# A change to a kernel

A Trainium2 kernel in raw Bass. Each change is traced through the code before it is run; then its result is given, and at the end why.

## The inputs

From the reference program:

~~~python
D_MODEL = 1024
BATCH = 1
SEQ = 512
DEPTH = 1
D_MIX = D_MODEL
ATTN_HEAD_DIM = 64
ATTN_HEADS = (D_MIX // 2) // ATTN_HEAD_DIM
ATTN_KV_HEADS = 2
ATTN_WIDTH = ATTN_HEADS * ATTN_HEAD_DIM
ATTN_KV_WIDTH = ATTN_KV_HEADS * ATTN_HEAD_DIM
WINDOW = 128
BLOCK = 128
ROPE_THETA = 10000.0
GLA_HEADS = 4
GLA_WIDTH = D_MIX - ATTN_WIDTH
GLA_DV = GLA_WIDTH // GLA_HEADS
GLA_DK = GLA_DV // 2
GLA_QK_WIDTH = GLA_HEADS * GLA_DK
GLA_GATE_RANK = 16
GLA_GATE_TAU = 16.0
GLA_CHUNK = 64
D_FF = 2816
PLE_DIM = 256
EPS = 1e-6
IN_SIZES = (ATTN_WIDTH, ATTN_KV_WIDTH, ATTN_KV_WIDTH,
            GLA_QK_WIDTH, GLA_QK_WIDTH, GLA_WIDTH, GLA_GATE_RANK, GLA_WIDTH)
D_IN = sum(IN_SIZES)
DEPTH_2 = 2
MEM_LEN = 256
BLOCK_Q = 128
CONV_W = 3
CONV_CH = D_MODEL // 2
DIFF_HEADS = 4
DIFF_HEAD_DIM = 64
DIFF_V_DIM = 2 * DIFF_HEAD_DIM
DIFF_QK = DIFF_HEADS * 2 * DIFF_HEAD_DIM
DIFF_WIDTH = DIFF_HEADS * DIFF_V_DIM
EVEN_IN = 3 * CONV_CH + 2 * DIFF_QK + DIFF_WIDTH
SB_HEADS = 16
def setup_inputs(seed=0):
    out = dict(first_inputs(seed))
    for name, value in second_inputs(seed + 1).items():
        if name != "x":
            out[name + "_2"] = value
    return out
def setup_inputs(seed=0):
    import zlib
    import numpy as np
    out = dict(_drawn_inputs(seed))
    spreads = {}
    factors = {'q_norm': 8.0,
     'k_norm': 7.386,
     'attn_sinks': 8.0,
     'ple_gate_norm': 4.704,
     'norm_xattn_2': 8.0,
     'norm_mem_2': 8.0,
     'norm_ffn_2': 3.997,
     'even_q_gain_2': 7.149,
     'even_k_gain_2': 7.4,
     'even_subln_2': 6.174,
     'x_q_gain_2': 8.0,
     'x_k_gain_2': 8.0}
    for name, (base, spread) in spreads.items():
        noise = np.random.default_rng([zlib.crc32(name.encode()), seed]).standard_normal(out[name].shape)
        drawn = base * np.exp(spread * noise) if base else spread * noise
        out[name] = __import__('jax').numpy.asarray(drawn.astype(out[name].dtype))
    for name, factor in factors.items():
        out[name] = (out[name] * factor).astype(out[name].dtype)
    return out
~~~

## The kernel

This version passes the check below. Parts that the changes do not touch are left out, as marked.

~~~python
from contextlib import ExitStack
import concourse.bass as bass
import numpy as np
from concourse import mybir
P = 128
SEQ = 512
D = 1024
KT = D // P
DFF = 2816
FT = DFF // P
EPS = 1e-6
NEG = -1e30
TILES = 16
SLAB = TILES * P
NB = SEQ // P
MEM = 256
# ... lines 17 to 21 left out
GROUPS = [8, 8, 6]
DOWN = KT // 2
MLP_SLABS = sum(GROUPS) + DOWN * len(GROUPS)
MIX1_SLABS = 10
MIX1_FIRST = 6
EVEN_SLABS = 12
EVEN_FIRST = 6
# ... lines 29 to 31 left out
AT_MIX1 = AT_MLP1 + MLP_SLABS
AT_MLP2 = AT_MIX1 + MIX1_SLABS + DOWN
AT_PLE = AT_MLP2 + MLP_SLABS
AT_EVEN = AT_PLE + 1 + DOWN
# ... lines 36 to 44 left out
OFF = [0, 4 * P, 7 * P, 9 * P]
# ... lines 46 to 49 left out
CROSS_ITEMS = [(h, half) for h in range(4) for half in range(2)]
STICK_ITEMS = 16 * NB
STICK_DEPTH = 4
SOFTPLUS_LINEAR = 30.0
Z_BANKS = [4, 5, 6, 7, 0, 1]
OP_SLIDE = 2 * KT
# ... lines 56 to 61 stand in the diff
        out[name] = at
# ... lines 63 to 73 left out
    def done(self, sem):
        k = sem.name
        self.n[k] = self.n.get(k, 0) + 1
        self.eng.wait_ge(sem, self.i * self.per.get(k, 0) + self.n[k])
# ... lines 78 to 85 left out
def build(nc, wstream, gains, conv_w, lam_in, base, rope, later, gla_masks, alibi, gate_up,
          x_in, p_in, mem_in, out):
    ctx = ExitStack()
    with ctx:
        def sb(name, shape, dt=FP32, scope=ctx):
            return scope.enter_context(nc.sbuf_tensor(name, shape, dt))
        def sem(name):
            return ctx.enter_context(nc.semaphore(name))
# ... lines 94 to 97 left out
        op_hi = sb("op_hi", [P, KT, SEQ], FP32R)
        op_lo = sb("op_lo", [P, KT, SEQ], FP32R)
# ... lines 100 to 104 left out
        ident, ones, halves = cbase[:, 0, :], cbase[:, 1, :], cbase[:, 2, :]
# ... lines 106 to 112 stand in the diff
        sums = sb("sums", [P, SEQ])
# ... lines 114 to 116 left out
        def gcol(name, k=0, n=1):
            return g_sb[:, GAIN[name] + k:GAIN[name] + k + n]
# ... lines 119 to 135 left out
                m1_q = sb("m1_q", [P, 4, SEQ], FP32, t)
# ... lines 137 to 153 left out
                gl_end = sb("gl_end", [P, 2, NB], FP32, t)
# ... lines 155 to 160 stand in the diff
            ev_k = sb("ev_k", [P, 4, SEQ], FP32, s)
# ... lines 162 to 184 left out
        ps = ctx.enter_context(nc.psum_tensor("ps", [P, 8, SEQ], FP32))
# ... lines 186 to 188 left out
        slab_done = sem("slab_done")
        acc_free = sem("acc_free")
# ... lines 191 to 196 stand in the diff
        scaled_ready = sem("scaled_ready")
# ... lines 198 to 200 left out
        xsq_ready = sem("xsq_ready")
        xsq_used = sem("xsq_used")
        sums_summed = sem("sums_summed")
        rs_x_ready = sem("rs_x_ready")
        tile_ready = sem("tile_ready")
        sq_ready = sem("sq_ready")
        sq_summed = sem("sq_summed")
        rs_ready = sem("rs_ready")
        rs_used = sem("rs_used")
        v_step = sem("v_step")
        a_step = sem("a_step")
        s_ready = sem("s_ready")
        m_ready = sem("m_ready")
        e_ready = sem("e_ready")
# ... lines 215 to 220 left out
        slide_copied = sem("slide_copied")
# ... lines 222 to 239 left out
        emb_done = sem("emb_done")
# ... lines 241 to 257 left out
        aux = {k: sem("landed_" + k) for k in
# ... lines 259 to 264 stand in the diff
            if AT_EVEN + EVEN_FIRST <= c < AT_EVEN + EVEN_SLABS:
                return 2
            return 2 * (c % 2)
        def acc(c, j):
            return ps[:, pair_of(c) + j, :]
        def acc_rows(c):
            b = pair_of(c)
            return ps[:, b:b + 2, :].rearrange("p b (r n) -> p (b r) n", r=2)
# ... lines 273 to 327 left out
        def _(pe):
            n = {"op": 0, "h": 0, "sq": 0, "job": 0, "rot": 0, "it": 0, "xsq": 0, "norm": 0}
            mm_ = nc.tensor.matmul
            def start_slab(c, off=0):
# ... lines 332 to 338 stand in the diff
                        pe.wait_ge(wait[0], wait[1] + (k + 1))
                    for j in range(2):
                        o, w = acc(c, j)[:, 0:cols], slice((j * kt + k) * P, (j * kt + k + 1) * P)
# ... lines 342 to 347 stand in the diff
                wh = w_hi[:, c % 4, :].rearrange("p (k n) -> p k n", k=KT)
                wl = w_lo[:, c % 4, :].rearrange("p (k n) -> p k n", k=KT)
                for r in range(rows // P):
                    o = acc_rows(c)[:, r, :]
                    for k in range(KT):
                        xh, xl = hi[:, k, r * P:(r + 1) * P], lo[:, k, r * P:(r + 1) * P]
                        mm_(o, xh, wh[:, k, :], start=(k == 0), stop=False)
# ... lines 355 to 363 stand in the diff
                        start=(k == 0), stop=(k == tiles - 1)).then_inc(sq_summed, 1)
                    n["sq"] += 1
                n["job"] += 1
            def sum_rows(cols=SEQ, columns=True):
                n["xsq"] += KT
                pe.wait_ge(xsq_used, n["xsq"])
                if n["norm"]:
                    pe.wait_ge(rs_x_ready, n["norm"])
                if n["job"]:
                    pe.wait_ge(rs_ready, n["job"])
                mm = mm_(ps[:, SS, 0:cols], ones, sums[:, 0:cols], start=True, stop=True)
                if columns:
                    for b in range(cols // P):
                        mm = mm_(ps[:, 5, b:b + 1], sums[:, b * P:(b + 1) * P], ones[:, 0:1],
                                 start=True, stop=True)
                mm.then_inc(sums_summed, 1)
                n["norm"] += 1
            def mlp(at):
                def up(c, off=0, wait=None):
                    to_features(c, off, wait=wait)
                def down(c, size, off, h):
                    for d in range(DOWN):
                        to_features(c + d, off, h_hi, h_lo, size, wait=(h_ready, h) if d == 0 else None)
                up(at, wait=(op_ready, n["op"]))
                sum_rows(columns=False)
                with pe.Fori(0, 2) as i:
                    for f in range(1, 8):
                        up(at + f, 12 * i)
                    down(at + 8, 8, 12 * i, 8 * i + n["h"])
                    up(at + 12, 12 * i)
                for f in range(1, GROUPS[2]):
                    up(at + 24 + f)
                down(at + 24 + GROUPS[2], GROUPS[2], 0, n["h"] + 16)
                n["op"] += KT
# ... lines 398 to 428 stand in the diff
                pe.wait_ge(rs_used, n["job"])
                pe.wait_ge(acc_free, slabs + 2)
# ... lines 431 to 477 left out
            to_features(c + 4)
            rotate(m1_k[:], job + 4)
# ... lines 480 to 485 stand in the diff
            n["op"] += KT
            def slide_scores(i, t, b):
                lo = max(b - 1, 0) * P
                w = (b + 1) * P - lo
# ... lines 490 to 500 stand in the diff
                w = 2 if b else 1
                if b == 0 and t >= 1:
                    pe.wait_ge(slide_copied, t)
# ... lines 504 to 511 left out
            pe.wait_ge(ident_ready, 1)
# ... lines 513 to 519 stand in the diff
                    pe.wait_ge(gl_qk_ready, l)
# ... lines 521 to 577 left out
            for o in range(KT):
                if o >= 2:
                    pe.wait_ge(tile_ready, TILES_PLE + o - 1)
                for k in range(2):
                    w = slice((o * 2 + k) * P, (o * 2 + k + 1) * P)
                    mm_(acc(c, o % 2), w_hi[:, c % 4, w], pl_hi[:, k, :], start=(k == 0), stop=False)
# ... lines 584 to 592 stand in the diff
                if d == 0:
                    sum_rows()
# ... lines 595 to 608 left out
            def diff_out(it, h, b):
                if b == 0 and h >= 1:
                    pe.wait_ge(tile_ready, TILES_DIFF + h)
                for a in range(b + 1):
                    mm = mm_(ps[:, 1, b * P:(b + 1) * P], ev_v[:, a, h * P:(h + 1) * P],
# ... lines 614 to 621 stand in the diff
                sum_squares(1)
            project(AT_EVEN + EVEN_SLABS)
            def cross(at, layer):
                keys, values = KEYS(at), 2 - KEYS(at)
                def out_bank(h, d):
                    return values + 1 if d == 0 else (keys + 1 if h < 3 else values)
                def project_keys(h):
# ... lines 629 to 632 left out
                    for k in range(KT):
                        if h == 0:
                            pe.wait_ge(mem_ready, KT * layer + k + 1)
                        for j in range(2):
# ... lines 637 to 640 left out
                                skip_group_check=True)
# ... lines 642 to 653 stand in the diff
                            mm_(o, xh, wh[:, k, :], start=(k == 0), stop=False)
                            mm_(o, xl, wh[:, k, :], start=False, stop=False)
                            mm = mm_(o, xh, wl[:, k, :], start=False, stop=(k == KT - 1))
                    mm.then_inc(slab_done, 1)
                for d in range(4):
# ... lines 659 to 673 stand in the diff
                        h, half = CROSS_ITEMS[i]
                        if half == 0:
                            pe.wait_ge(rs_used, n["job"])
                        if i >= 2:
                            pe.wait_ge(e_ready, i0 + i - 1)
# ... lines 679 to 757 left out
            N = STICK_ITEMS
# ... lines 759 to 767 left out
            mlp(AT_CONV1)
# ... lines 769 to 775 stand in the diff
                    return
                act.wait_ge(w_landed[c % 2], 16 * half + 16 * (c // 2 + 1))
                if c >= 4:
                    act.wait_ge(slab_done, off + (c - 3))
                elif c == 3:
                    act.wait_ge(slab_done, off + 1)
                f_(w_hi[:, c % 4, :], w_raw[:, c % 2, :], ACT.Copy).then_inc(w_hi_ready, 1)
# ... lines 783 to 791 left out
            def square_made(src, slab=None):
                if slab is not None:
                    act.wait_ge(acc_free, slab + 3)
                else:
# ... lines 796 to 809 stand in the diff
                    act.wait_ge(xsq_used, n["xsq"] - 1)
                f_(sq[:, n["xsq"] % 2, 0:src.shape[1]], src, ACT.Square).then_inc(xsq_ready, 1)
                n["xsq"] += 1
            def norm_x(name, at, early, update=None):
                def high_part(k):
                    f_(op_hi[:, k, :], x[:, k, :], ACT.Copy, scale=gcol(name, k)).then_inc(op_hi_ready, 1)
                def updated(k):
                    if at:
                        act.wait_ge(acc_free, at - DOWN + k // 2 + 3)
                    else:
# ... lines 820 to 834 stand in the diff
                for k in range(KT - 2, KT):
                    square_sum(x[:, k, :])
            def inverse_rms_x(row=rs_x, columns=rs_col[:, 0:NB]):
                n["norm"] += 1
                act.wait_ge(sums_summed, n["norm"])
                pairs = [(row[:], ps[:, SS, 0:row.shape[1]])]
                if columns is not None:
                    pairs.append((columns, ps[:, 5, 0:columns.shape[1]]))
                for dst, src in pairs:
                    f_(dst, src, ACT.Ln, bias=gcol("eps"), scale=1.0 / D).then_inc(a_step, 1)
                    done(a_step)
                for dst, _ in pairs:
                    ins = f_(dst, dst, ACT.Exp, scale=-0.5)
                ins.then_inc(rs_x_ready, 1)
# ... lines 849 to 900 left out
            def attention(N, exps, copies, c, between):
                i0 = n["it"]
                for i in range(N + 1):
                    if i < N:
# ... lines 905 to 912 stand in the diff
            act.wait_ge(gains_landed, 16)
            norm_x("ffn1", 0, True)
# ... lines 915 to 948 left out
            f_(sp, sp, ACT.Ln, bias=1.0).then_inc(soft_ready, 1)
            def slide_exps(it, i):
                t, b = SLIDE_ITEMS[i]
# ... lines 952 to 958 stand in the diff
            act.wait_ge(op_ready, OP_SLIDE + 4)
# ... lines 960 to 976 left out
            mlp(AT_MLP2)
# ... lines 978 to 986 stand in the diff
                    f_(pl_g[:, j, :], pl_g[:, j, :], ACT.Sigmoid).then_inc(gated, 1)
            for d in range(DOWN - 1):
# ... lines 989 to 1010 left out
            f_(stat[:, 12:14], stat[:, 12:14], ACT.Exp).then_inc(lam_exps, 1)
            act.wait_ge(bias_ready, 1)
# ... lines 1013 to 1019 stand in the diff
            for d in range(DOWN):
                high(AT_EVEN + EVEN_SLABS + d + 3)
            def cross(at, layer):
# ... lines 1023 to 1026 left out
                act.wait_ge(aux[f"mem{layer}"], 16)
                for k in range(KT):
                    if layer == 0:
# ... lines 1030 to 1042 stand in the diff
                        square_made(cr_k[:, 2 * h + k, :], at + 4 + 2 * h)
# ... lines 1044 to 1080 left out
            N = STICK_ITEMS
# ... lines 1082 to 1111 left out
        def _(dve):
            mine = Signals(dve)
            done = mine.done
            n = {"op": 0, "job": 0, "it": 0, "rot": 0, "h": 0, "taps": 0, "tile": 0, "xsq": 0,
                 "x_op": 0, "norm": 0}
            v = nc.vector
            def cut(src, hi, lo, signal):
                v.tensor_copy(hi, src).then_inc(v_step, 1)
                done(v_step)
                v.tensor_tensor(lo, src, hi.bitcast(FP32), ALU.subtract).then_inc(signal, 1)
                done(signal)
            def operand(k, src):
                cut(src, op_hi[:, k, :], op_lo[:, k, :], op_ready)
# ... lines 1125 to 1131 stand in the diff
                    n["job"] += 1
                else:
                    ins.then_inc(v_step, 1)
                    done(v_step)
            def low_part(name, k):
                n["x_op"] += 1
                n["op"] += 1
                dve.wait_ge(op_hi_ready, n["x_op"])
                v.scalar_tensor_tensor(op_lo[:, k, :], x[:, k, :], gcol(name, k), op_hi[:, k, :].bitcast(FP32),
                                       ALU.mult, ALU.subtract).then_inc(op_ready, 1)
                done(op_ready)
            def add_squares(k, cols=SEQ):
                src = sq[:, n["xsq"] % 2, 0:cols]
                n["xsq"] += 1
                dve.wait_ge(xsq_ready, n["xsq"])
                if k == 0:
                    v.tensor_copy(sums[:, 0:cols], src).then_inc(xsq_used, 1)
# ... lines 1149 to 1161 stand in the diff
            def use_rs_x():
                n["norm"] += 1
                dve.wait_ge(rs_x_ready, n["norm"])
            def rs_rows(rows, n_cols, c0=0):
                return rs_col[:, c0:c0 + rows].unsqueeze(2).to_broadcast([P, rows, n_cols])
            def head_norm(tiles, gains_, cols=SEQ):
                for i, (tile, g) in enumerate(zip(tiles, gains_)):
                    apply(tile, tile, g, cols, last=(i == len(tiles) - 1))
            def onto_x(c, d, off=0, half=1.0):
                dve.wait_ge(slab_done, off + (c + 1))
                for j in range(2):
                    ins = v.scalar_tensor_tensor(x[:, 2 * d + j, :], acc(c, j), half, x[:, 2 * d + j, :],
                                                 ALU.mult, ALU.add)
                    if j:
                        ins.then_inc(acc_free, 1)
                        done(acc_free)
                    else:
                        ins.then_inc(v_step, 1)
                        done(v_step)
            def keep(c, dsts, scale=None):
                dve.wait_ge(slab_done, c + 1)
                for j, dst in enumerate(dsts):
# ... lines 1184 to 1186 left out
                    else:
                        ins = v.scalar_tensor_tensor(dst, acc(c, j), scale, rs_x[:], ALU.mult, ALU.mult)
# ... lines 1189 to 1191 left out
                    else:
                        ins.then_inc(v_step, 1)
                        done(v_step)
            def keep_rows(c, dst, cols=256):
# ... lines 1196 to 1210 stand in the diff
                        v.tensor_tensor(u_buf[:, 0, :], acc(c, 0), rs_x[:], ALU.mult).then_inc(scaled_ready, 1)
                        done(scaled_ready)
                        v.tensor_tensor(u_buf[:, 1, :], acc(c, 1), rs_x[:], ALU.mult).then_inc(acc_free, 1)
# ... lines 1214 to 1253 left out
                for f in range(1, GROUPS[2]):
# ... lines 1255 to 1261 stand in the diff
                mx, negm = stat[:, st:st + 2], stat[:, st + 2:st + 4]
# ... lines 1263 to 1270 left out
            def probabilities(it, s, width, sinks=False, lam=None):
# ... lines 1272 to 1285 left out
                else:
                    v.tensor_scalar(r[:, 1:2], r[:, 1:2], lam, None, ALU.mult).then_inc(v_step, 1)
                    done(v_step)
                    v.tensor_scalar(a, a, r[:, 0:1], None, ALU.mult).then_inc(v_step, 1)
# ... lines 1290 to 1296 stand in the diff
                        maxs(i0 + i, i)
                    if 1 <= i <= N:
# ... lines 1299 to 1313 stand in the diff
            cos, sin = m1_c[:, 0:SEQ], m1_c[:, SEQ:2 * SEQ]
# ... lines 1315 to 1366 left out
            def slide_between(k):
                if k < 2:
                    keep(c + 6 + k, [m1_gog[:, 2 * k, :], m1_gog[:, 2 * k + 1, :]])
                elif k == 2:
# ... lines 1371 to 1389 stand in the diff
                                       gl_e[:], ALU.mult)
            def gl_decays(l):
                half, size = 1 << (l - 1), 1 << l
# ... lines 1393 to 1405 left out
            def gl_masked(l):
                for bp in range(2):
                    dve.wait_ge(gl_p_ready, 2 * l + bp + 1)
                    if l >= 1:
                        dve.wait_ge(gl_pv_done, 2 * (l - 1) + bp + 1)
                    raw = ps[:, 4 + 2 * bp:6 + 2 * bp, :].rearrange("p c (a n) -> p (c a) n", n=P)
                    v.tensor_tensor(gl_a[:, bp, :, :], raw, spread(gl_mask[:, l, :], 8),
                                    ALU.mult).then_inc(gl_a_ready, 1)
                    done(gl_a_ready)
# ... lines 1415 to 1418 left out
            dve.wait_ge(gl_p_ready, 2 * (LEVELS + 1))
            blocks = b_flat.rearrange("p (a n) -> p a n", n=P)
# ... lines 1421 to 1426 stand in the diff
            v.tensor_tensor(gl_e[:].rearrange("p (a n) -> p a n", n=P), ends.to_broadcast([P, 2 * NB, P]),
                            blocks, ALU.subtract).then_inc(gl_e_ready, 1)
            done(gl_e_ready)
            dve.wait_ge(gl_x_ready, LEVELS + 2)
            gl_mul(gl_k, m1_gk).then_inc(gl_qk_ready, 1)
# ... lines 1432 to 1438 stand in the diff
            done(gl_s_ready)
            for b in range(2, NB):
                dve.wait_ge(gl_s_ready, b - 1)
                for t in range(2):
                    ins = v.scalar_tensor_tensor(gl_state[:, b, t, :], gl_state[:, b - 1, t, :],
# ... lines 1444 to 1459 left out
            for h in range(4):
# ... lines 1461 to 1464 left out
                operand(4 + h, tmp[:])
            update_and_norm(AT_MIX1 + MIX1_SLABS, "ffn2")
# ... lines 1467 to 1482 stand in the diff
                dve.wait_ge(slab_done, c + 1)
                for j in range(2):
                    v.tensor_tensor(pl_g[:, j, :], acc(c, j), rs_x[:], ALU.mult).then_inc(gate_scaled, 1)
# ... lines 1486 to 1491 stand in the diff
                    ins = v.tensor_tensor(x[:, k, :], x[:, k, :], tmp[:], ALU.add)
                    if j:
                        ins.then_inc(acc_free, 1)
# ... lines 1495 to 1558 left out
            v.tensor_scalar(stat[:, 15:16], gcol("subln"), 1.0 - LAM0, None, ALU.mult).then_inc(v_step, 1)
            done(v_step)
# ... lines 1561 to 1571 stand in the diff
                    dve.wait_ge(pv_ready, it + 1)
                    v.tensor_copy(ev_q[:, h, :], ps[:, 1, :]).then_inc(tile_ready, 1)
                    done(tile_ready)
# ... lines 1575 to 1581 stand in the diff
                operand(4 + h, tmp[:])
            update_and_norm(AT_EVEN + EVEN_SLABS, "x0")
            def cross(at, layer):
# ... lines 1585 to 1606 left out
                def norm_keys(h):
                    head_norm([cr_k[:, 2 * h + k, :] for k in range(2)], [gcol(f"xk{layer}", k) for k in range(2)],
                              MEM)
# ... lines 1610 to 1615 left out
                if layer == 0:
# ... lines 1617 to 1624 stand in the diff
                    if i < N:
# ... lines 1626 to 1662 left out
            N = STICK_ITEMS
# ... lines 1664 to 1703 left out
    kt = w.shape[0] // P
# ... lines 1705 to 1730 left out
    for size in GROUPS:
# ... lines 1732 to 1754 left out
        size, half = 1 << l, 1 << (l - 1)
# ... lines 1756 to 1769 left out
    slabs = _mlp(i["ffn1_w_gate"][0], i["ffn1_w_up"][0], i["ffn1_w_down"][0])
# ... lines 1771 to 1798 left out
    cols = {
        "ffn1": bp(i["ffn1_norm"][0]), "mix": bp(i["mix_norm"][0]), "ffn2": bp(i["ffn2_norm"][0]),
        "ple_gate": bp(i["ple_gate_norm"][0]), "ple": bp(i["ple_norm"][0]),
        "q": bp(twice(i["q_norm"][0])), "k": bp(twice(i["k_norm"][0])), "gate_b": bp(i["gla_b_gate"][0]),
        "gla_out": bp(i["gla_out_norm"][0]), "eq": bp(twice(i["even_q_gain_2"][0])),
        "ek": bp(twice(i["even_k_gain_2"][0])), "subln": bp(i["even_subln_2"][0]),
# ... lines 1805 to 1841 left out
~~~

## The check

Each version is built for the chip and then run in the instruction-level simulator with its race detector on. The run must end, and the outputs must be finite and agree with the reference within bounds. A version can fail by a data race, a semaphore race, a deadlock, NaN or inf, wrong values, a read of memory that it has not written, or a refusal by the build. The simulator fills memory that was never written with NaN and refuses most reads of bytes that still belong to an earlier tile. The race detector takes semaphore waits and drains, with what follows from them, as order. Queue order serves between TensorE's matmuls and transposes, except in the row-tile case below; on another engine it does not order a compute instruction's write after an earlier compute instruction's read, whatever the distance. It also counts as data races, when nothing orders them, two engines on one PSUM bank and 32-partition quadrant, reads included; two matmuls from different row tiles of one tiling mode into one bank and quadrant; and two Pool instructions in which different Q7 cores both read or both write the same 16 partitions, the cores being counted from each operand's start partition. A wait on an engine's compute instruction covers its earlier compute instructions. Most reads of SBUF or PSUM bytes last written under another tensor's name are refused, padding included.

## Change 1, to the kernel above

~~~diff
--- before.py
+++ after.py
@@ -56,6 +56,13 @@
 TILES_PLE = 4
 TILES_DIFF = TILES_PLE + KT - 1
 LEVELS = 7
+def spread_quarters(slabs, steps):
+    at = {}
+    for q in range(4 * slabs):
+        at.setdefault(q * steps // (4 * slabs), []).append(q)
+    return at, {i: q // 4 for i, qs in at.items() for q in qs if q % 4 == 3}
+SLIDE_QUARTERS, SLIDE_ENDS = spread_quarters(MIX1_SLABS - MIX1_FIRST, 14)
+DIFF_QUARTERS, DIFF_ENDS = spread_quarters(EVEN_SLABS - EVEN_FIRST, 14)
 def column_map(sizes):
     at, out = 0, {}
     for name, n in sizes:
@@ -106,7 +113,7 @@
         g_sb = sb("g_sb", [P, GAINS])
         stat = sb("stat", [P, 32])
         sq = sb("sq", [P, 2, SEQ])
-        rs = sb("rs", [P, SEQ])
+        rs = sb("rs", [P, 2, SEQ])
         rs_x = sb("rs_x", [P, SEQ])
         rs_mem = sb("rs_mem", [P, MEM])
         rs_col = sb("rs_col", [P, 8])
@@ -155,6 +162,7 @@
         with ExitStack() as s:
             pl_e = sb("pl_e", [P, KT, SEQ], FP32, s)
             pl_g = sb("pl_g", [P, 2, SEQ], FP32, s)
+            rs_emb = sb("rs_emb", [P, SEQ], FP32, s)
         with ExitStack() as s:
             ev_y = sb("ev_y", [P, 4, SEQ], FP32, s)
             ev_q = sb("ev_q", [P, 4, SEQ], FP32, s)
@@ -191,6 +199,7 @@
         x_landed = [sem(f"x_landed{q}") for q in range(4)]
         base_landed = sem("base_landed")
         gains_landed = sem("gains_landed")
+        op_used = sem("op_used")
         op_hi_ready = sem("op_hi_ready")
         op_ready = sem("op_ready")
         h_ready = sem("h_ready")
@@ -259,6 +268,7 @@
                ["m1_c", "gup", "gl_mask", "p", "bias", "lam", "mem0", "mem1", "taps0", "taps1", "od_mask"]}
         out_written = sem("out_written")
         SS = 4
+        JOB_BANKS = [4, 7]
         def pair_of(c):
             if AT_MIX1 + MIX1_FIRST <= c < AT_MIX1 + MIX1_SLABS:
                 return 0
@@ -332,7 +342,7 @@
                 pe.wait_ge(w_ready, off + (c + 1))
                 same = pair_of(c) == pair_of(c - 1)
                 pe.wait_ge(acc_free, off + (c + (2 if same else 1)))
-            def to_features(c, off=0, hi=op_hi, lo=op_lo, kt=KT, cols=SEQ, wait=None):
+            def to_features(c, off=0, hi=op_hi, lo=op_lo, kt=KT, cols=SEQ, wait=None, last=False):
                 start_slab(c, off)
                 for k in range(kt):
                     if wait is not None:
@@ -342,6 +352,8 @@
                         mm_(o, w_hi[:, c % 4, w], hi[:, k, 0:cols], start=(k == 0), stop=False)
                         mm_(o, w_hi[:, c % 4, w], lo[:, k, 0:cols], start=False, stop=False)
                         mm = mm_(o, w_lo[:, c % 4, w], hi[:, k, 0:cols], start=False, stop=(k == kt - 1))
+                    if last and k < kt - 1:
+                        mm.then_inc(op_used, 1)
                 mm.then_inc(slab_done, 1)
             def to_positions(c, hi=op_hi, lo=op_lo, rows=SEQ):
                 start_slab(c)
@@ -355,9 +367,10 @@
                         mm_(o, xl, wh[:, k, :], start=False, stop=False)
                         mm = mm_(o, xh, wl[:, k, :], start=False, stop=(k == KT - 1))
                 mm.then_inc(slab_done, 1)
-            def sum_squares(tiles, mat=ones, cols=SEQ, bank=SS):
-                if n["job"] >= 1:
-                    pe.wait_ge(rs_ready, n["job"])
+            def sum_squares(tiles, mat=ones, cols=SEQ, bank=None):
+                if n["job"] >= 2:
+                    pe.wait_ge(rs_ready, n["job"] - 1)
+                bank = JOB_BANKS[n["job"] % 2] if bank is None else bank
                 for k in range(tiles):
                     pe.wait_ge(sq_ready, n["sq"] + 1)
                     mm_(ps[:, bank, 0:cols], mat, sq[:, n["sq"] % 2, 0:cols],
@@ -398,31 +411,31 @@
                 n["h"] += FT
             def project(at):
                 for d in range(DOWN):
-                    to_features(at + d, wait=(op_ready, n["op"]) if d == 0 else None)
+                    to_features(at + d, wait=(op_ready, n["op"]) if d == 0 else None, last=(d == DOWN - 1))
                 n["op"] += KT
-            def half_features(c, j):
-                if j == 0:
+            def quarter_features(c, q):
+                if q == 0:
                     start_slab(c)
-                for k in range(KT):
+                j = q // 2
+                for k in range(KT // 2 * (q % 2), KT // 2 * (q % 2 + 1)):
                     w = slice((j * KT + k) * P, (j * KT + k + 1) * P)
                     mm_(acc(c, j), w_hi[:, c % 4, w], op_hi[:, k, :], start=(k == 0), stop=False)
                     mm_(acc(c, j), w_hi[:, c % 4, w], op_lo[:, k, :], start=False, stop=False)
                     mm = mm_(acc(c, j), w_lo[:, c % 4, w], op_hi[:, k, :], start=False, stop=(k == KT - 1))
-                if j:
+                if q == 3:
                     mm.then_inc(slab_done, 1)
-            def half_positions(c, half):
-                if half == 0:
+            def quarter_positions(c, r):
+                if r == 0:
                     start_slab(c)
                 wh = w_hi[:, c % 4, :].rearrange("p (k n) -> p k n", k=KT)
                 wl = w_lo[:, c % 4, :].rearrange("p (k n) -> p k n", k=KT)
-                for r in (2 * half, 2 * half + 1):
-                    o = acc_rows(c)[:, r, :]
-                    for k in range(KT):
-                        xh, xl = op_hi[:, k, r * P:(r + 1) * P], op_lo[:, k, r * P:(r + 1) * P]
-                        mm_(o, xh, wh[:, k, :], start=(k == 0), stop=False)
-                        mm_(o, xl, wh[:, k, :], start=False, stop=False)
-                        mm = mm_(o, xh, wl[:, k, :], start=False, stop=(k == KT - 1))
-                if half:
+                o = acc_rows(c)[:, r, :]
+                for k in range(KT):
+                    xh, xl = op_hi[:, k, r * P:(r + 1) * P], op_lo[:, k, r * P:(r + 1) * P]
+                    mm_(o, xh, wh[:, k, :], start=(k == 0), stop=False)
+                    mm_(o, xl, wh[:, k, :], start=False, stop=False)
+                    mm = mm_(o, xh, wl[:, k, :], start=False, stop=(k == KT - 1))
+                if r == 3:
                     mm.then_inc(slab_done, 1)
             def attention(slabs, items, score_parts, p_blocks, outputs, turn_banks, between):
                 i0, N, T = n["it"], len(items), len(turn_banks)
@@ -480,6 +493,8 @@
             pe.wait_ge(aux["gup"], 16)
             pe.wait_ge(acc_free, c + 2 + 3)
             for t in range(2):
+                if t:
+                    pe.wait_ge(rs_ready, n["job"])
                 mm = mm_(ps[:, 6 + t, :], m1_gup[:, t, :], m1_glr[:], start=True, stop=True)
             mm.then_inc(gate_ready, 1)
             to_features(c + 5)
@@ -490,11 +505,8 @@
                 return [(ps[:, 4 + 2 * (i % 2) + j, 0:w], m1_q[64 * j:64 * j + 64, t, b * P:(b + 1) * P],
                          m1_k[64 * j:64 * j + 64, lo:(b + 1) * P], m1_band[:, 2 * P - w:2 * P]) for j in range(2)]
             def slide_between(i):
-                k = i // 2
-                if k < 2:
-                    half_features(AT_MIX1 + MIX1_FIRST + k, i % 2)
-                elif k < MIX1_SLABS - MIX1_FIRST:
-                    half_positions(AT_MIX1 + MIX1_FIRST + k, i % 2)
+                for q in SLIDE_QUARTERS.get(i, []):
+                    (quarter_features if q < 8 else quarter_positions)(AT_MIX1 + MIX1_FIRST + q // 4, q % 4)
             def slide_blocks(it, t, b):
                 return [m1_s[:, it % 2, j, a * P:(a + 1) * P] for j in range(2) for a in range(2 if b else 1)]
             def slide_out(it, t, b):
@@ -513,7 +525,8 @@
             pe.wait_ge(band_ready, 1)
             attention(AT_MIX1 + MIX1_FIRST, SLIDE_ITEMS, slide_scores, slide_blocks, slide_out, [2],
                       slide_between)
-            pe.wait_ge(op_ready, n["op"] + 4)
+            pe.wait_ge(slide_copied, 4)
+            pe.wait_ge(e_ready, n["it"])
             def gl_products(l):
                 q, k = (m1_gq, m1_gk) if l == 0 else (gl_q, gl_k)
                 if l > 0:
@@ -584,9 +597,12 @@
                     mm_(acc(c, o % 2), w_hi[:, c % 4, w], pl_lo[:, k, :], start=False, stop=False)
                     mm = mm_(acc(c, o % 2), w_lo[:, c % 4, w], pl_hi[:, k, :], start=False, stop=(k == 1))
                 mm.then_inc(emb_done if o < KT - 1 else slab_done, 1)
-            sum_squares(KT)
             sum_rows(columns=False)
-            project(AT_PLE + 1)
+            to_features(AT_PLE + 1, wait=(op_ready, n["op"]))
+            sum_rows(columns=False)
+            for d in range(1, DOWN):
+                to_features(AT_PLE + 1 + d, last=(d == DOWN - 1))
+            n["op"] += KT
             c = AT_EVEN
             for d in range(4):
                 to_features(c + d, wait=(op_ready, n["op"]) if d == 0 else None)
@@ -614,8 +630,8 @@
                              ev_pt[:, it % 2, a * P:(a + 1) * P], start=(a == 0), stop=(a == b))
                 mm.then_inc(pv_ready, 1)
             def diff_between(i):
-                if i < 2 * (EVEN_SLABS - EVEN_FIRST):
-                    half_features(AT_EVEN + EVEN_FIRST + i // 2, i % 2)
+                for q in DIFF_QUARTERS.get(i, []):
+                    quarter_features(AT_EVEN + EVEN_FIRST + q // 4, q % 4)
             pe.wait_ge(bias_ready, 1)
             attention(AT_EVEN + EVEN_FIRST, DIFF_ITEMS, diff_scores, diff_blocks, diff_out, [0], diff_between)
             for h in range(4):
@@ -642,12 +658,14 @@
                             mm = mm_(o, w_lo[:, c % 4, w], cr_mhi[:, k, :], start=False, stop=(k == KT - 1),
                                      skip_group_check=True)
                     mm.then_inc(slab_done, 1)
-                def project_values(h):
+                def project_values(h, meanwhile=None):
                     c = at + 5 + 2 * h
                     start_slab(c)
                     wh = w_hi[:, c % 4, :].rearrange("p (k n) -> p k n", k=KT)
                     wl = w_lo[:, c % 4, :].rearrange("p (k n) -> p k n", k=KT)
                     for r in range(2):
+                        if r and meanwhile is not None:
+                            meanwhile()
                         o = ps[:, values, r * 256:(r + 1) * 256]
                         for k in range(KT):
                             xh, xl = cr_mhi[:, k, r * P:(r + 1) * P], cr_mlo[:, k, r * P:(r + 1) * P]
@@ -659,15 +677,14 @@
                     to_features(at + d, wait=(op_ready, n["op"]) if d == 0 else None)
                     if d == 0:
                         sum_rows(columns=False)
-                        if layer == 0:
-                            sum_rows(MEM)
-                    if d >= 1:
+                    else:
                         sum_squares(2)
+                    if d == 2 and layer == 0:
+                        sum_rows(MEM)
                 n["op"] += KT
                 project_keys(0)
                 sum_squares(2)
-                project_values(0)
-                sum_squares(2, ones, MEM, keys)
+                project_values(0, lambda: sum_squares(2, ones, MEM, keys))
                 i0, N = n["it"], len(CROSS_ITEMS)
                 for i in range(N + 2):
                     if i < N:
@@ -769,7 +786,8 @@
         @block.scalar
         def _(act):
             done = Signals(act).done
-            n = {"sq": 0, "job": 0, "tile": 0, "it": 0, "h": 0, "conv": 0, "summed": 0, "xsq": 0, "norm": 0}
+            n = {"sq": 0, "job": 0, "tile": 0, "it": 0, "h": 0, "conv": 0, "summed": 0, "xsq": 0, "norm": 0,
+                 "used": 0}
             f_ = nc.scalar.activation
             def high(c, off=0, half=0):
                 if c >= SLABS:
@@ -796,14 +814,16 @@
                     n["tile"] += 1
                     act.wait_ge(tile_ready, n["tile"])
                 square(src)
-            def inverse_rms(size, cols=SEQ, tiles=1, bank=SS):
+            def inverse_rms(size, cols=SEQ, tiles=1, bank=None):
                 n["summed"] += tiles
                 act.wait_ge(sq_summed, n["summed"])
-                if n["job"] >= 1:
-                    act.wait_ge(rs_used, n["job"])
-                f_(rs[:, 0:cols], ps[:, bank, 0:cols], ACT.Ln, bias=gcol("eps"), scale=1.0 / size).then_inc(a_step, 1)
+                if n["job"] >= 2:
+                    act.wait_ge(rs_used, n["job"] - 1)
+                bank = JOB_BANKS[n["job"] % 2] if bank is None else bank
+                o = rs[:, n["job"] % 2, 0:cols]
+                f_(o, ps[:, bank, 0:cols], ACT.Ln, bias=gcol("eps"), scale=1.0 / size).then_inc(a_step, 1)
                 done(a_step)
-                f_(rs[:, 0:cols], rs[:, 0:cols], ACT.Exp, scale=-0.5).then_inc(rs_ready, 1)
+                f_(o, o, ACT.Exp, scale=-0.5).then_inc(rs_ready, 1)
                 n["job"] += 1
             def square_sum(src):
                 if n["xsq"] >= 2:
@@ -820,15 +840,15 @@
                         act.wait_ge(x_landed[k // 2], 16)
                 for k in range(KT - 2):
                     updated(k)
-                    if early:
-                        high_part(k)
+                    if not early:
+                        n["used"] += 1
+                        act.wait_ge(op_used, n["used"])
+                    high_part(k)
                     square_sum(x[:, k, :])
+                if not early:
+                    n["used"] += 1
                 if update is not None:
                     update()
-                if not early:
-                    act.wait_ge(slab_done, at)
-                    for k in range(KT - 2):
-                        high_part(k)
                 for k in range(KT - 2, KT):
                     updated(k)
                     high_part(k)
@@ -905,8 +925,8 @@
                         exps(i0 + i, i)
                     if i >= 1:
                         copies(i0 + i - 1, i - 1)
-                    if i % 2 and i < 2 * between:
-                        high(c + i // 2 + 3)
+                    if i in between:
+                        high(c + between[i] + 3)
                 n["it"] += N
             logs_and_exps()
             high(0)
@@ -952,7 +972,7 @@
                 exponentials(it, m1_s, 2 * P if b else P, sinks=2 * t)
             attention(len(SLIDE_ITEMS), slide_exps,
                       lambda it, i: copy_turned(it, m1_pt, 4 * P if SLIDE_ITEMS[i][1] else 2 * P, [2]),
-                      c + MIX1_FIRST, MIX1_SLABS - MIX1_FIRST)
+                      c + MIX1_FIRST, SLIDE_ENDS)
             act.wait_ge(acc_free, AT_MIX1 + 7 + 3)
             f_(m1_gog[:], m1_gog[:], ACT.Silu).then_inc(silu_ready, 1)
             logs_and_exps()
@@ -978,9 +998,15 @@
             norm_x("ple_gate", AT_PLE, True)
             high(AT_PLE + 3)
             for k in range(KT):
-                square_made(pl_e[:, k, :], AT_PLE if k == KT - 1 else None)
-            inverse_rms(D, tiles=KT)
-            inverse_rms_x(columns=None)
+                if k < KT - 1:
+                    n["tile"] += 1
+                    act.wait_ge(tile_ready, n["tile"])
+                else:
+                    act.wait_ge(acc_free, AT_PLE + 3)
+                square_sum(pl_e[:, k, :])
+                if k == 1:
+                    inverse_rms_x(columns=None)
+            inverse_rms_x(rs_emb, None)
             def gate(d):
                 for j in range(2):
                     act.wait_ge(gate_scaled, 2 * d + j + 1)
@@ -1013,7 +1039,7 @@
             attention(len(DIFF_ITEMS),
                       lambda it, i: exponentials(it, ev_s, (DIFF_ITEMS[i][1] + 1) * P),
                       lambda it, i: copy_turned(it, ev_pt, (DIFF_ITEMS[i][1] + 1) * P, [0]),
-                      c + EVEN_FIRST, EVEN_SLABS - EVEN_FIRST)
+                      c + EVEN_FIRST, DIFF_ENDS)
             for h in range(4):
                 square_made(ev_q[:, h, :])
                 inverse_rms(P)
@@ -1030,13 +1056,13 @@
                         square_sum(cr_m[:, k, :])
                     f_(cr_mhi[:, k, :], cr_m[:, k, :], ACT.Copy, scale=gcol(f"mem{layer}", k)
                        ).then_inc(mem_hi_ready, 1)
-                if layer == 0:
-                    inverse_rms_x(rs_mem, rs_col[:, NB:NB + 2])
                 high(at + 4)
                 for h in range(4):
                     for k in range(2):
                         square_made(cr_q[:, 2 * h + k, :], at + h)
                     inverse_rms(2 * P, tiles=2)
+                    if h == 1 and layer == 0:
+                        inverse_rms_x(rs_mem, rs_col[:, NB:NB + 2])
                     high(at + h + 2 + 3)
                 def square_keys(h):
                     for k in range(2):
@@ -1125,7 +1151,7 @@
                 n["op"] += 1
             def apply(dst, src, gain, cols=SEQ, last=True):
                 dve.wait_ge(rs_ready, n["job"] + 1)
-                ins = v.scalar_tensor_tensor(dst, src, gain, rs[:, 0:cols], ALU.mult, ALU.mult)
+                ins = v.scalar_tensor_tensor(dst, src, gain, rs[:, n["job"] % 2, 0:cols], ALU.mult, ALU.mult)
                 if last:
                     ins.then_inc(rs_used, 1)
                     done(rs_used)
@@ -1149,13 +1175,12 @@
                 else:
                     v.tensor_tensor(sums[:, 0:cols], sums[:, 0:cols], src, ALU.add).then_inc(xsq_used, 1)
                 done(xsq_used)
-            def norm_x(name, update, early=False):
+            def norm_x(name, update):
                 for k in range(KT - 2):
-                    if early:
-                        low_part(name, k)
+                    low_part(name, k)
                     add_squares(k)
                 update()
-                for k in range(0 if not early else KT - 2, KT):
+                for k in range(KT - 2, KT):
                     low_part(name, k)
                 for k in range(KT - 2, KT):
                     add_squares(k)
@@ -1196,15 +1221,18 @@
                 dve.wait_ge(slab_done, c + 1)
                 v.tensor_tensor(dst, acc_rows(c)[:, :, 0:cols], rs_rows(NB, cols), ALU.mult).then_inc(acc_free, 1)
                 done(acc_free)
-            def update_and_norm(c, name, scale=1.0, early=False):
+            def update_and_norm(c, name, scale=1.0, also=None):
                 for d in range(DOWN - 1):
                     onto_x(c + d, d, 0, scale)
-                last = lambda: onto_x(c + DOWN - 1, DOWN - 1, 0, scale)
+                def last():
+                    onto_x(c + DOWN - 1, DOWN - 1, 0, scale)
+                    if also is not None:
+                        also()
                 if name is None:
                     last()
                 else:
-                    norm_x(name, last, early)
-            def mlp(at, name, conv=False, scale=0.5):
+                    norm_x(name, last)
+            def mlp(at, name, conv=False, scale=0.5, also=None):
                 def up(c, f, i):
                     dve.wait_ge(slab_done, 12 * i + (c + 1))
                     if conv:
@@ -1255,7 +1283,7 @@
                     up(at + 24 + f, 16 + f, 0)
                 n["h"] += FT
                 n["taps"] += 2 * FT if conv else 0
-                update_and_norm(at + 24 + GROUPS[2], name, scale, early=True)
+                update_and_norm(at + 24 + GROUPS[2], name, scale, also)
             def maxima(it, width, sinks=None):
                 dve.wait_ge(s_ready, it + 1)
                 st = 16 * (it % 2)
@@ -1290,7 +1318,7 @@
                     done(v_step)
                     v.scalar_tensor_tensor(a, b, r[:, 1:2], a, ALU.mult, ALU.add).then_inc(p_ready, 1)
                     done(p_ready)
-            def attention(N, maxs, probs, outs, between):
+            def attention(N, maxs, probs, outs, between, ends):
                 i0 = n["it"]
                 for i in range(N + 3):
                     if i < N:
@@ -1299,15 +1327,15 @@
                         probs(i0 + i - 1, i - 1)
                     if i >= 3:
                         outs(i0 + i - 3, i - 3)
-                    if i % 2:
-                        between(i // 2)
+                    if i in ends:
+                        between(ends[i])
                 n["it"] += N
             v.memset(stat[:, 30:31], 0.0).then_inc(acc_free, 1)
             done(acc_free)
             v.memset(stat[:, 31:32], 0.0).then_inc(acc_free, 1)
             done(acc_free)
             dve.wait_ge(gains_landed, 16)
-            norm_x("ffn1", lambda: None, True)
+            norm_x("ffn1", lambda: None)
             mlp(AT_MLP1, "mix")
             use_rs_x()
             c = AT_MIX1
@@ -1371,19 +1399,18 @@
                     keep_rows(c + 8, m1_gv[:, :, P:3 * P])
                 elif k == 3:
                     keep_rows(c + 9, m1_gv[:, :, 3 * P:4 * P], cols=P)
-                    operand(0, m1_q[:, 0, :])
             def slide_out(it, i):
                 t, b = SLIDE_ITEMS[i]
                 if b == NB - 1:
                     dve.wait_ge(pv_ready, it + 1)
                     v.tensor_copy(m1_q[:, t, :], ps[:, 3, :]).then_inc(slide_copied, 1)
                     done(slide_copied)
-                    if t:
-                        operand(t, m1_q[:, t, :])
             attention(len(SLIDE_ITEMS),
                       lambda it, i: maxima(it, 2 * P if SLIDE_ITEMS[i][1] else P, 2 * SLIDE_ITEMS[i][0]),
                       lambda it, i: probabilities(it, m1_s, 2 * P if SLIDE_ITEMS[i][1] else P, sinks=True),
-                      slide_out, slide_between)
+                      slide_out, slide_between, SLIDE_ENDS)
+            for t in range(4):
+                operand(t, m1_q[:, t, :])
             b_flat = m1_b[:].rearrange("p a n -> p (a n)")
             def gl_mul(dst, src):
                 return v.tensor_tensor(dst[:].rearrange("p a n -> p (a n)"), src[:].rearrange("p a n -> p (a n)"),
@@ -1421,6 +1448,7 @@
             ends = blocks[:, :, P - 1:P]
             v.tensor_copy(gl_e[:], b_flat).then_inc(gl_e_ready, 1)
             done(gl_e_ready)
+            gl_masked(LEVELS)
             dve.wait_ge(gl_x_ready, LEVELS + 1)
             gl_mul(gl_q, m1_gq).then_inc(v_step, 1)
             done(v_step)
@@ -1432,7 +1460,6 @@
             done(gl_qk_ready)
             v.tensor_copy(gl_end[:].rearrange("p a b -> p (a b)").unsqueeze(2), ends).then_inc(gl_e_ready, 1)
             done(gl_e_ready)
-            gl_masked(LEVELS)
             dve.wait_ge(gl_x_ready, LEVELS + 3)
             dve.wait_ge(gl_u_ready, 1)
             v.tensor_copy(gl_state[:, 1, :, :], ps[:, 6:8, 0:P]).then_inc(gl_s_ready, 1)
@@ -1467,16 +1494,20 @@
             dve.wait_ge(aux["p"], 16)
             for k in range(2):
                 cut(pl_p[:, k, :], pl_hi[:, k, :], pl_lo[:, k, :], p_cut)
-            mlp(AT_MLP2, "ple_gate")
-            for o in range(KT):
-                if o < KT - 1:
-                    dve.wait_ge(emb_done, o + 1)
-                else:
-                    dve.wait_ge(slab_done, AT_PLE + 1)
-                v.tensor_copy(pl_e[:, o, :], acc(AT_PLE, o % 2)).then_inc(
-                    tile_ready if o < KT - 1 else acc_free, 1)
-                done(tile_ready if o < KT - 1 else acc_free)
-            head_norm([pl_e[:, k, :] for k in range(KT)], [gcol("ple", k) for k in range(KT)])
+            def keep_embedding(first, end):
+                for o in range(first, end):
+                    if o < KT - 1:
+                        dve.wait_ge(emb_done, o + 1)
+                    else:
+                        dve.wait_ge(slab_done, AT_PLE + 1)
+                    v.tensor_copy(pl_e[:, o, :], acc(AT_PLE, o % 2)).then_inc(
+                        tile_ready if o < KT - 1 else acc_free, 1)
+                    done(tile_ready if o < KT - 1 else acc_free)
+            mlp(AT_MLP2, "ple_gate", also=lambda: keep_embedding(0, 3))
+            keep_embedding(3, KT)
+            for k in range(KT):
+                add_squares(k)
+            use_rs_x()
             use_rs_x()
             def gate(d):
                 c = AT_PLE + 1 + d
@@ -1486,6 +1517,9 @@
                     done(gate_scaled)
                 for j in range(2):
                     k = 2 * d + j
+                    v.scalar_tensor_tensor(pl_e[:, k, :], pl_e[:, k, :], gcol("ple", k), rs_emb[:], ALU.mult,
+                                           ALU.mult).then_inc(v_step, 1)
+                    done(v_step)
                     dve.wait_ge(gated, k + 1)
                     v.tensor_tensor(tmp[:], pl_g[:, j, :], pl_e[:, k, :], ALU.mult).then_inc(v_step, 1)
                     done(v_step)
@@ -1561,11 +1595,8 @@
             def diff_between(k):
                 if k < 4:
                     convolve(k)
-                elif k < 6:
+                else:
                     out_gate(k - 4)
-                elif k < 8:
-                    for t in range(2 * (k - 6), 2 * (k - 6) + 2):
-                        operand(t, ev_y[:, t, :])
             def diff_out(it, i):
                 h, b = DIFF_ITEMS[i]
                 if b == NB - 1:
@@ -1575,7 +1606,9 @@
             attention(len(DIFF_ITEMS),
                       lambda it, i: maxima(it, (DIFF_ITEMS[i][1] + 1) * P),
                       lambda it, i: probabilities(it, ev_s, (DIFF_ITEMS[i][1] + 1) * P, lam=neg_lam),
-                      diff_out, diff_between)
+                      diff_out, diff_between, DIFF_ENDS)
+            for t in range(4):
+                operand(t, ev_y[:, t, :])
             dve.wait_ge(tile_ready, TILES_DIFF + 4)
             for h in range(4):
                 apply(tmp[:], ev_q[:, h, :], stat[:, 15:16])
@@ -1617,8 +1650,8 @@
                     use_rs_x()
                 keep_keys(0)
                 norm_queries(3)
+                norm_keys(0)
                 keep_values(0)
-                norm_keys(0)
                 i0, N = n["it"], len(CROSS_ITEMS)
                 for i in range(N + 3):
                     it = i0 + i
~~~

### Trace

**Step 1. Inventory, hunk by hunk.**
- `spread_quarters` makes tables for `SLIDE_QUARTERS` (16 quarters) and `DIFF_QUARTERS` (24), each over 14 steps.
- `rs` grows to `[P, 2, SEQ]`, 2 KiB more per partition; `rs_emb` joins `pl_e`, `pl_g`; semaphore `op_used` is new; `JOB_BANKS = [4, 7]`.
- `to_features` gains `last`, incrementing `op_used` for k = 0..6.
- `sum_squares` and `inverse_rms` alternate bank and `rs` row, with waits one job back.
- `half_*` become `quarter_*`; the gate matmul into bank 7 gets a `rs_ready` wait.
- Before the GLA products, `op_ready` gives way to `slide_copied` and `e_ready`.
- The embedding norm moves from `sum_squares(KT)` to `sums` and a second `sum_rows`, result in `rs_emb`.
- Cross: `sum_rows(MEM)` moves to d == 2; head 0's key sums run inside `project_values`.
- ACT: high parts follow `op_used`; `between` is a dict; `square_sum(pl_e)` is new.
- DVE: `norm_x` always early, `also` callback, `ends`, operands moved after attention, `gl_masked(LEVELS)` earlier, `keep_embedding`, `add_squares` for the embedding, gate multiplies `pl_e`, `norm_keys` before `keep_values`.

**Step 2. Quarter tables.** Slide: q*14//16 puts q = 0,1 at step 0, q = 3 at 2, q = 7 at 6, q = 11 at 9, q = 15 at 13. `SLIDE_ENDS` is {2:0, 6:1, 9:2, 13:3}. Diff: q*14//24 gives ends {1:0, 4:1, 6:2, 8:3, 11:4, 13:5}. Each step has at most one end, so the dict loses none. Quarters 0 and 1 cover k 0..3 and 4..7 of j = 0; `start` at k == 0 and `stop` at k == 7 still fall once per bank half. `quarter_positions` has r = 0..3, one row block each. The consumer calls `slide_between(0..3)` and `diff_between(0..5)` match 4 and 6 slabs. These close.

**Step 3. `op_used`.** Can ACT overwrite `op_hi[:, k, :]` while the projection still reads it? The last slab issues `mm.then_inc(op_used, 1)` after both j for k, seven times. ACT waits for 1..6 at k = 0..5, then `n["used"] += 1` brings the count to 7. For k = 6, 7 `updated(k)` waits for `acc_free` at `at - DOWN + 6`, which needs the last slab finished. `low_part` writes `op_lo` only after `op_hi_ready`, thus after the same matmuls, since matmuls complete in program order. The PLE loop marks its last d as well, so the counts stay matched. No hang: tiles 0..5 need only slabs d = 0..2.

**Step 4. Alternating jobs.** Job m uses bank 4 or 7 and `rs` row m % 2. PE waits `rs_ready >= n["job"] - 1`, so job m−2's bank was read; ACT waits `rs_used >= n["job"] - 1`, so row m % 2 was consumed by job m−2. `sum_rows` into bank 4 waits on all jobs with `rs_ready, n["job"]`. The t = 1 gate matmul into bank 7 waits for all jobs. Rotation banks stand in lines left out; nothing is concluded about them.

**Step 5. Early `keep_embedding(0, 3)`.** Does DVE hang inside `last`? It has already issued `onto_x` of the last slab. PE needs `acc_free` for AT_PLE and then gives `emb_done` 1 and 2 without waiting for a copy; for o = 2 it waits `tile_ready >= TILES_PLE + 1`, given by copy 0. ACT's k = 6, 7 depend on `acc_free`, already incremented. No cycle appears.

**Step 6. The second use of `sums`.** Question: what orders the first `sum_rows` read of `sums` before the embedding's squares replace it?

PE order after the embedding matmuls: the o = 7 matmul increments `slab_done`, then `sum_rows(columns=False)` issues `mm_(ps[:, SS, 0:cols], ones, sums[:, 0:cols], ...)`, incrementing `sums_summed`. Its waits are `xsq_used`, `rs_x_ready` and `rs_ready`; all hold PE back and none holds DVE back.

DVE order: `keep_embedding(3, KT)`, whose last trip waits `slab_done, AT_PLE + 1`; then `for k in range(KT): add_squares(k)`; only after it `use_rs_x()` twice. `add_squares(0)` waits only `xsq_ready`, then `v.tensor_copy(sums[:, 0:cols], src)`.

ACT order: k = 0 waits `tile_ready`, then `square_sum(pl_e[:, 0, :])`; k = 1 likewise. Only after the k = 1 square does it call `inverse_rms_x(columns=None)`, which waits `sums_summed`.

**Step 7. Every possible path for that order.** With X the `xsq` count after the x norm, the two embedding squares raise `xsq_ready` to X+1 and X+2. `square_sum` waits `xsq_used >= n["xsq"] - 1`, a DVE count. `tile_ready` comes from DVE copies fed by `emb_done`, before the `sum_rows` matmul in PE order. `high(AT_PLE + 3)` waits for `slab_done` AT_PLE, earlier still. DVE's strongest PE wait is `slab_done >= AT_PLE + 1`, set by the o = 7 embedding matmul, the instruction just before the `sum_rows` matmul. A wait covers that instruction and earlier ones, not the next.

So the copy for k = 0 and the add for k = 1 both write `sums` with nothing after the PE read of the x sums. The square for k = 2 comes after ACT's `sums_summed` wait, so only from k = 2 is DVE ordered. The body of `add_squares` is printed in full from `src = ...` to `done(xsq_used)` and has no such wait.

Previously `add_squares(0)` was not called here; the embedding went through `sq` and PE directly, and `use_rs_x` stood before the next visible use of `sums`. The opposite order would also put embedding squares in the x norm. In time, the PE read probably starts during the o = 7 copy, so the values may be right; the two accesses are nevertheless unordered.

**Step 8. Remaining places.** The second `sum_rows` waits `xsq_used` eight higher and `rs_x_ready` from ACT's k == 1 call, so it does not hang. `rs_emb` is written by ACT before the second `rs_x_ready`, and DVE takes two `use_rs_x` before reading it; it is read under its own name. `gl_masked(LEVELS)` follows the wait `gl_p_ready, 2 * (LEVELS + 1)` and then needs `gl_pv_done` for level 6, whose products come from the earlier `gl_masked` calls. In cross, `norm_keys(0)` before `keep_values(0)` fits PE, which sums keys midway through the values slab. The slide operands now follow every `keep`, hence every reader of `op_hi`.

**Step 9. Weighing.** The one fault found is the unordered write of `sums` at `add_squares(0)` and `add_squares(1)` against the first `sum_rows` matmul of the PLE phase. It needs no unusual schedule for a detector that goes by waits; no earlier hang or refused operand was found, though omitted lines limit that. The forecast is a data race in SBUF between DVE and TensorE.

Verdict before the run: it fails with a data race (chance of passing: 6 in 100).

### Result

The version failed with a data race.

~~~text
RaceCondition: Single-core race (core 0)
WRITE(sums) without proper synchronization with prior op READ(sums) which is PE instruction #4518, but this WRITE is only synchronized with PE instructions through #4517.
Prior Instruction I-4140 :  PE Matmult wait:S[rs_ready]>=9 out=[dt.float32@ps_set+2048:[[4096, 128], [1, 512]]] in=[dt.float32@sums_set:[[512, 128], [1, 512]], dt.float32@cbase_set+128:[[384, 128], [1, 128]]] start_tensor_calc=True stop_tensor_calc=True tile_size=(128, 128) tile_position=(0, 0)  update:S[sums_summed]++1
Current Instruction I-15905 : DVE TensorCopy wait:S[xsq_ready]>=33 out=[dt.float32@sums_set:[[512, 128], [1, 512]]] in=[dt.float32@sq_set:[[1024, 128], [1, 512]]]  update:S[xsq_used]++1
~~~

## Trying a fix

Steps 6 and 7 found it: DVE I-15905 is `add_squares(0)` writing `sums`; PE I-4140, #4518, is the first PLE `sum_rows`, while DVE knows only #4517, the o = 7 matmul. The first `use_rs_x()` must precede both early adds.

~~~diff
--- before.py
+++ after.py
@@ -1506,7 +1506,7 @@
             mlp(AT_MLP2, "ple_gate", also=lambda: keep_embedding(0, 3))
             keep_embedding(3, KT)
+            use_rs_x()
             for k in range(KT):
                 add_squares(k)
-            use_rs_x()
             use_rs_x()
             def gate(d):
~~~

The moved wait follows ACT's `sums_summed` wait, so both early writes of `sums` come after #4518. It should not deadlock: ACT's first two squares need only earlier `xsq_used` counts and fill the two `sq` rows, and every embedding copy precedes the wait. Counts stay unchanged, and `rs_emb` still has its second wait. The main risk is a later race that this one hid, in the bank 7 jobs or the cross layers, where lines are left out. Chance of passing: 77 in 100.

The patched version passed the check.

The run confirms that the moved wait cures this race in the simulator; the patched version was not run on a chip. It also waits for ACT's `Ln` and `Exp`, giving up the first two adds' overlap with that norm. The try's "must precede" is too strong: a `sums_summed` wait before the k = 0 copy would order the same read. No hunk was tested alone, so none is proven separately.

## Why change 1 failed

The rule, from the check: a write must be ordered after an earlier read on another engine by semaphore waits or drains, or by what follows from them, and a wait on a compute instruction covers it and the earlier compute instructions of its engine, not the next one.

Before the change the embedding squares went through `sq` and `sum_squares(KT)`, and `use_rs_x()` came before the next write of `sums` in the printed lines.

The Trainium skill's page "Trainium Architecture — The Big Picture" calls unsynchronised concurrent access to one memory a real hazard, so a chip could corrupt the x norm.

The trace in hindsight. Steps 6 and 7 decided it. Step 2's "once per bank half" should read once per bank, since `acc(c, j)` is one whole bank. Step 4's "Job m uses bank 4 or 7" leaves out the key sums, which pass their own bank `keys`. One reason is too narrow: Step 3 says that tiles 0..5 need only slabs d = 0..2, which holds for their updates of `x`, but their high parts also wait for `op_used`, which only the last slab gives. The printed lines show no wait of that slab on those high parts, so the conclusion of no hang stands. Step 4 left the rotation banks open, and Step 8's GLA and key orders rest partly on left-out lines. The patched version keeps those changes and passed, which settles them for the simulator only. Step 7's remark that the read probably starts during the o = 7 copy is a timing guess, not measured.

To carry over. When a second reduction is moved onto a shared accumulation buffer, check that its first overwrite is ordered after the previous reader, for example by a wait on that reader or, where it is a compute instruction, on a later compute instruction of its engine. A wait on the instruction queued just before that reader does not cover it.
